# Earlier staging of the first quad's last down-projection rows, reordered final combine, and a chunk-grouped output layout

A Trainium2 kernel in raw Bass, reviewed for correctness before it was run.

## The reference

~~~python
import jax, jax.numpy as jnp
from jax import lax
import numpy as np
D_MODEL = 1024
BATCH = 1
SEQ = 256
DEPTH = 2
HEAD_DIM = 64
N_HEADS_SB = 8
N_HEADS_RET = 8
N_HEADS_SWA = 16
N_KV_SWA = 4
WINDOW = 128
Q_BLOCK = 128
RET_CHUNK = 128
ROPE_THETA = 10000.0
N_GROUPS = 4
EXPERTS_PER_GROUP = 8
N_EXPERTS = N_GROUPS * EXPERTS_PER_GROUP
TOP_K_IN_GROUP = 2
D_EXPERT = 512
MOE_BLOCK = 256
EPS = 1e-6
W_SB = N_HEADS_SB * HEAD_DIM
W_RET = N_HEADS_RET * HEAD_DIM
IN_AB = 3 * W_SB + 4 * W_RET
OUT_AB = W_SB + W_RET
W_Q_SWA = N_HEADS_SWA * HEAD_DIM
W_KV_SWA = N_KV_SWA * HEAD_DIM
IN_C = W_Q_SWA + 2 * W_KV_SWA
N_EVEN = (DEPTH + 1) // 2
N_ODD = DEPTH // 2
kernel_name = 'hybrid_sb_retnet_swa_hmoe'
def rms_norm(x, g):
    xf = x.astype(jnp.float32)
    y = xf * lax.rsqrt(jnp.mean(jnp.square(xf), axis=-1, keepdims=True) + EPS)
    return (y * g.astype(jnp.float32)).astype(x.dtype)
def rope_tables(seq):
    pos = jnp.arange(seq, dtype=jnp.float32)
    inv = ROPE_THETA ** (-jnp.arange(0, HEAD_DIM, 2, dtype=jnp.float32) / HEAD_DIM)
    ang = pos[:, None] * inv[None, :]
    return jnp.cos(ang), jnp.sin(ang)
def apply_rope(x, cos, sin):
    half = x.shape[-1] // 2
    xf = x.astype(jnp.float32)
    x1, x2 = xf[..., :half], xf[..., half:]
    c = cos[None, :, None, :]
    s = sin[None, :, None, :]
    return jnp.concatenate([x1 * c - x2 * s, x2 * c + x1 * s], axis=-1).astype(x.dtype)
def stick_breaking_attention(q, k, v):
    B, S, H, d = q.shape
    scale = d ** -0.5
    outs = []
    for start in range(0, S, Q_BLOCK):
        end = start + Q_BLOCK
        qb = q[:, start:end]
        kb = k[:, :end]
        vb = v[:, :end]
        z = jnp.einsum('bqhd,bkhd->bhqk', qb, kb).astype(jnp.float32) * scale
        qpos = start + jnp.arange(Q_BLOCK)
        kpos = jnp.arange(end)
        strict = kpos[None, :] < qpos[:, None]
        log_fail = jnp.where(strict, jax.nn.log_sigmoid(-z), 0.0)
        after = lax.cumsum(log_fail, axis=3, reverse=True) - log_fail
        w = jnp.where(strict, jnp.exp(jax.nn.log_sigmoid(z) + after), 0.0)
        outs.append(jnp.einsum('bhqk,bkhd->bqhd', w.astype(vb.dtype), vb))
    return jnp.concatenate(outs, axis=1)
def retention_chunkwise(q, k, v):
    B, S, H, d = q.shape
    C = RET_CHUNK
    n = S // C
    q = q.astype(jnp.float32)
    k = k.astype(jnp.float32) * (d ** -0.5)
    v = v.astype(jnp.float32)
    log_g = jnp.log(1.0 - 2.0 ** (-5.0 - jnp.arange(H, dtype=jnp.float32)))
    idx = jnp.arange(C, dtype=jnp.float32)
    diff = idx[:, None] - idx[None, :]
    decay_in = jnp.where(diff[None] >= 0, jnp.exp(log_g[:, None, None] * jnp.maximum(diff, 0.0)[None]), 0.0)
    xi = jnp.exp(log_g[:, None] * (idx[None, :] + 1.0))
    zeta = jnp.exp(log_g[:, None] * (C - 1.0 - idx[None, :]))
    g_chunk = jnp.exp(log_g * C)
    def to_chunks(t):
        return t.reshape(B, n, C, H, d).transpose(1, 0, 3, 2, 4)
    def step(R, inp):
        qi, ki, vi = inp
        inner = jnp.einsum('bhqd,bhkd->bhqk', qi, ki) * decay_in[None]
        o = jnp.einsum('bhqk,bhke->bhqe', inner, vi) + jnp.einsum('bhqd,bhde->bhqe', qi, R) * xi[None, :, :, None]
        R = R * g_chunk[None, :, None, None] + jnp.einsum('bhkd,bhke->bhde', ki * zeta[None, :, :, None], vi)
        return R, o
    R0 = jnp.zeros((B, H, d, d), jnp.float32)
    _, o = lax.scan(step, R0, (to_chunks(q), to_chunks(k), to_chunks(v)))
    return o.transpose(1, 0, 3, 2, 4).reshape(B, S, H, d)
def head_group_norm(y, gain):
    B, S, H, d = y.shape
    mu = jnp.mean(y, axis=-1, keepdims=True)
    var = jnp.mean(jnp.square(y - mu), axis=-1, keepdims=True)
    yn = (y - mu) * lax.rsqrt(var + EPS)
    return yn.reshape(B, S, H * d) * gain.astype(jnp.float32)
def sliding_window_gqa_sinks(q, k, v, sinks):
    B, S, Hq, d = q.shape
    Hkv = k.shape[2]
    G = Hq // Hkv
    W = WINDOW
    nb = S // W
    qb = q.reshape(B, nb, W, Hkv, G, d)
    def band(t):
        tp = jnp.pad(t, ((0, 0), (W, 0), (0, 0), (0, 0))).reshape(B, nb + 1, W, Hkv, d)
        return jnp.concatenate([tp[:, :-1], tp[:, 1:]], axis=2)
    kband, vband = band(k), band(v)
    s = jnp.einsum('bnqhgd,bnkhd->bnhgqk', qb, kband).astype(jnp.float32) * (d ** -0.5)
    qi = jnp.arange(W)[:, None]
    kj = jnp.arange(2 * W)[None, :]
    rel = qi + W - kj
    local = (rel >= 0) & (rel < W)
    blk = jnp.arange(nb)[:, None, None]
    valid = local[None] & ((blk > 0) | (kj[None] >= W))
    s = jnp.where(valid[None, :, None, None], s, -jnp.inf)
    sink = sinks.astype(jnp.float32).reshape(Hkv, G)[None, None, :, :, None, None]
    m = jnp.maximum(jnp.max(s, axis=-1, keepdims=True), sink)
    p = jnp.exp(s - m)
    p = p / (jnp.sum(p, axis=-1, keepdims=True) + jnp.exp(sink - m))
    o = jnp.einsum('bnhgqk,bnkhd->bnqhgd', p.astype(vband.dtype), vband)
    return o.reshape(B, S, Hq, d)
def mixer_ab(hn, w_in, gn_gain, w_out, cos, sin):
    B, S, _ = hn.shape
    proj = hn @ w_in
    cuts = list(np.cumsum([W_SB, W_SB, W_SB, W_RET, W_RET, W_RET])[:])
    qa, ka, va, qr, kr, vr, gr = jnp.split(proj, cuts, axis=-1)
    heads = lambda t, h: t.reshape(B, S, h, HEAD_DIM)
    a = stick_breaking_attention(heads(qa, N_HEADS_SB), heads(ka, N_HEADS_SB), heads(va, N_HEADS_SB))
    r = retention_chunkwise(apply_rope(heads(qr, N_HEADS_RET), cos, sin),
                            apply_rope(heads(kr, N_HEADS_RET), cos, sin),
                            heads(vr, N_HEADS_RET))
    r = head_group_norm(r, gn_gain) * jax.nn.silu(gr.astype(jnp.float32))
    cat = jnp.concatenate([a.reshape(B, S, W_SB), r.astype(a.dtype)], axis=-1)
    return cat @ w_out
def mixer_c(hn, w_in, b_in, sinks, w_out, b_out, cos, sin):
    B, S, _ = hn.shape
    proj = hn @ w_in + b_in
    q, k, v = jnp.split(proj, [W_Q_SWA, W_Q_SWA + W_KV_SWA], axis=-1)
    q = apply_rope(q.reshape(B, S, N_HEADS_SWA, HEAD_DIM), cos, sin)
    k = apply_rope(k.reshape(B, S, N_KV_SWA, HEAD_DIM), cos, sin)
    v = v.reshape(B, S, N_KV_SWA, HEAD_DIM)
    o = sliding_window_gqa_sinks(q, k, v, sinks)
    return o.reshape(B, S, W_Q_SWA) @ w_out + b_out
def hierarchical_moe(x, w_group, w_expert_router, w_gate, w_up, w_down):
    B, S, D = x.shape
    N = B * S
    M = MOE_BLOCK
    xf = x.reshape(N, D)
    group_probs = jax.nn.softmax((xf @ w_group).astype(jnp.float32), axis=-1)
    g_prob, g_idx = lax.top_k(group_probs, 1)
    e_logits = (xf @ w_expert_router).astype(jnp.float32).reshape(N, N_GROUPS, EXPERTS_PER_GROUP)
    e_logits = e_logits[jnp.arange(N), g_idx[:, 0]]
    e_prob, e_idx = lax.top_k(jax.nn.softmax(e_logits, axis=-1), TOP_K_IN_GROUP)
    e_prob = e_prob / jnp.sum(e_prob, axis=-1, keepdims=True)
    gate = (g_prob * e_prob).reshape(-1)
    eid = (g_idx * EXPERTS_PER_GROUP + e_idx).reshape(-1).astype(jnp.int32)
    tok = jnp.repeat(jnp.arange(N, dtype=jnp.int32), TOP_K_IN_GROUP)
    P = N * TOP_K_IN_GROUP
    order = jnp.argsort(eid)
    s_eid, s_tok, s_w = eid[order], tok[order], gate[order]
    counts = jnp.bincount(eid, length=N_EXPERTS).astype(jnp.int32)
    padded = ((counts + M - 1) // M) * M
    start = jnp.cumsum(counts) - counts
    pend = jnp.cumsum(padded)
    pstart = pend - padded
    dest = pstart[s_eid] + jnp.arange(P, dtype=jnp.int32) - start[s_eid]
    R = P + N_EXPERTS * M
    nblk = R // M
    row_tok = jnp.zeros((R,), jnp.int32).at[dest].set(s_tok)
    row_w = jnp.zeros((R,), s_w.dtype).at[dest].set(s_w)
    blk_exp = jnp.minimum(jnp.searchsorted(pend, jnp.arange(nblk, dtype=jnp.int32) * M, side='right'), N_EXPERTS - 1)
    xs = xf[row_tok].reshape(nblk, M, D)
    def expert_block(args):
        xb, e = args
        h = jax.nn.silu(xb @ w_gate[e]) * (xb @ w_up[e])
        return h @ w_down[e]
    ys = lax.map(expert_block, (xs, blk_exp)).reshape(R, D)
    y = jnp.zeros((N, D), ys.dtype).at[row_tok].add(ys * row_w[:, None].astype(ys.dtype))
    return y.reshape(B, S, D)
def setup_inputs(seed: int = 0) -> dict:
    key = jax.random.key(seed)
    ks = jax.random.split(key, 20)
    f32 = jnp.float32
    nrm = lambda k, shape, fan_in: jax.random.normal(k, shape, f32) * (fan_in ** -0.5)
    return {
        'x': jax.random.normal(ks[0], (BATCH, SEQ, D_MODEL), f32),
        'attn_norm_g': 1.0 + 0.02 * jax.random.normal(ks[1], (DEPTH, D_MODEL), f32),
        'ffn_norm_g': 1.0 + 0.02 * jax.random.normal(ks[2], (DEPTH, D_MODEL), f32),
        'w_in_ab': nrm(ks[3], (N_EVEN, D_MODEL, IN_AB), D_MODEL),
        'w_out_ab': nrm(ks[4], (N_EVEN, OUT_AB, D_MODEL), OUT_AB),
        'ret_gn_g': 1.0 + 0.02 * jax.random.normal(ks[5], (N_EVEN, W_RET), f32),
        'w_in_c': nrm(ks[6], (N_ODD, D_MODEL, IN_C), D_MODEL),
        'b_in_c': 0.02 * jax.random.normal(ks[7], (N_ODD, IN_C), f32),
        'sinks': 0.5 * jax.random.normal(ks[8], (N_ODD, N_HEADS_SWA), f32),
        'w_out_c': nrm(ks[9], (N_ODD, W_Q_SWA, D_MODEL), W_Q_SWA),
        'b_out_c': 0.02 * jax.random.normal(ks[10], (N_ODD, D_MODEL), f32),
        'w_group': nrm(ks[11], (DEPTH, D_MODEL, N_GROUPS), D_MODEL),
        'w_expert_router': nrm(ks[12], (DEPTH, D_MODEL, N_EXPERTS), D_MODEL),
        'w_gate': nrm(ks[13], (DEPTH, N_EXPERTS, D_MODEL, D_EXPERT), D_MODEL),
        'w_up': nrm(ks[14], (DEPTH, N_EXPERTS, D_MODEL, D_EXPERT), D_MODEL),
        'w_down': nrm(ks[15], (DEPTH, N_EXPERTS, D_EXPERT, D_MODEL), D_EXPERT),
        'final_norm_g': 1.0 + 0.02 * jax.random.normal(ks[16], (D_MODEL,), f32),
    }
def reference(x, attn_norm_g, ffn_norm_g, w_in_ab, w_out_ab, ret_gn_g, w_in_c, b_in_c, sinks,
              w_out_c, b_out_c, w_group, w_expert_router, w_gate, w_up, w_down, final_norm_g):
    S = x.shape[1]
    cos, sin = rope_tables(S)
    h = x
    for layer in range(DEPTH):
        i = layer // 2
        hn = rms_norm(h, attn_norm_g[layer])
        if layer % 2 == 0:
            mix = mixer_ab(hn, w_in_ab[i], ret_gn_g[i], w_out_ab[i], cos, sin)
        else:
            mix = mixer_c(hn, w_in_c[i], b_in_c[i], sinks[i], w_out_c[i], b_out_c[i], cos, sin)
        h = h + mix.astype(h.dtype)
        ff = hierarchical_moe(rms_norm(h, ffn_norm_g[layer]), w_group[layer], w_expert_router[layer],
                              w_gate[layer], w_up[layer], w_down[layer])
        h = h + ff.astype(h.dtype)
    return rms_norm(h, final_norm_g)
_drawn_inputs = setup_inputs
def setup_inputs(seed=0):
    import zlib
    import numpy as np
    out = dict(_drawn_inputs(seed))
    spreads = {}
    factors = {'sinks': 4.896, 'final_norm_g': 2.864}
    for name, (base, spread) in spreads.items():
        noise = np.random.default_rng([zlib.crc32(name.encode()), seed]).standard_normal(out[name].shape)
        drawn = base * np.exp(spread * noise) if base else spread * noise
        out[name] = __import__('jax').numpy.asarray(drawn.astype(out[name].dtype))
    for name, factor in factors.items():
        out[name] = (out[name] * factor).astype(out[name].dtype)
    return out
~~~

## The kernel before

This version passed the check below.

Parts that the change does not touch are left out, as marked.

~~~python
from contextlib import ExitStack
import numpy as np
import concourse.bass as bass
from concourse import mybir
F32 = mybir.dt.float32
I32 = mybir.dt.int32
ALU = mybir.AluOpType
ACT = mybir.ActivationFunctionType
AX_X = mybir.AxisListType.X
P = 128
D = 1024
S = 256
NB = S // P
KD = D // P
HD = 64
HALF = 512
DEPTH = 2
SB_HEADS = 8
SB_GROUPS = SB_HEADS // 2
RET_HEADS = 8
TRI = 384
AB_IN = 7
AB_UNITS = AB_IN + 2
SWA_HEADS = 16
KV_HEADS = 4
C_IN = 3
C_UNITS = C_IN + 2
C_COLS = [2 * HALF, 0, HALF]
C_CHUNKS = [0, 2, 4, 6, 1, 3, 5, 7]
C_LOW, C_HIGH = AB_UNITS + 1, AB_UNITS + 2
EXPERTS = 32
GROUPS = 4
PER_GROUP = EXPERTS // GROUPS
DE = 512
MH = DE // P
CAP = 32
QUAD = P // CAP
PASSES = S // CAP
QUADS = EXPERTS // QUAD
QUAD_UNITS = 3 * QUAD
ROUTER = GROUPS + EXPERTS
RING = 7
LOOP = 8
PARKED = 3
UNIT = 4096
SPARE = 4
HALF_UNIT = UNIT // 2
EARLY_LOADS = 1
EARLY_UPS = ({6: (0, 1)}, {4: (0, 2), 6: (1, 3)})
SECOND_QUAD = (1, 4)
PER_QUAD = 5
LOGIT_PITCH = 64
DESK = 2112
STORE = RING * UNIT + SPARE * UNIT + DESK
ARENA = STORE - RING * UNIT
EPS = 1e-6
BIG = 1e30
FAR = 1024
LEAST = float(np.finfo(np.float32).tiny)
NORMS = 2 * DEPTH + 1
EARLY = {"ident": 128, "before": 128, "neg_from": 128, "cos": NB * HD, "sin": NB * HD}
LATE = {"router": DEPTH * KD * ROUTER, "gn_gain": 4, "swa_mask": TRI, "slots": 2 * CAP, "ahead_of": PER_GROUP * PER_GROUP,
        "out_bias": KD}
def by_chunk(rows):
    return rows.reshape(-1, P, KD).transpose(1, 0, 2).reshape(P, -1)
def chunk_columns(w):
    return np.ascontiguousarray(w.reshape(D, P, KD).transpose(0, 2, 1).reshape(D, D))
def out_units_by_halves(w):
    return np.ascontiguousarray(w.reshape(2, 4, P, 2, HALF).transpose(0, 2, 3, 1, 4).reshape(2, P, UNIT))
def down_by_chunk(w):
    return np.ascontiguousarray(w.reshape(DEPTH, EXPERTS, DE, P, KD).swapaxes(3, 4).reshape(DEPTH, EXPERTS, DE, D))
def experts_aside(w):
    return np.ascontiguousarray(w.reshape(DEPTH, QUADS, QUAD, P, UNIT).swapaxes(2, 3))
def chunks_aside(w):
    return np.ascontiguousarray(w.reshape(DEPTH, QUADS, QUAD, P, KD, DE).transpose(0, 1, 3, 4, 2, 5))
def column_units(w, cols):
    return np.ascontiguousarray(np.stack([w[:, c:c + HALF].reshape(P, KD, HALF) for c in cols]))
def rotary_columns(w):
# ... lines 79 to 84 left out
def rope_by_feature():
    f32 = np.float32
    inv = f32(10000.0) ** (-np.arange(0, HD, 2, dtype=f32) / f32(HD))
    ang = np.arange(S, dtype=f32)[None, :] * np.tile(inv, P // (HD // 2))[:, None]
    return np.concatenate([np.cos(ang), np.sin(ang)], 1).astype(f32)
def tables(attn_norm_g, ffn_norm_g, final_norm_g, ret_gn_g, w_group, w_expert_router, b_out_c):
# ... lines 91 to 112 left out
    late = np.concatenate([router, gn_gain, swa, np.tile(row, (P, 1)), by_chunk(b_out_c)], 1)
    return gains.astype(f32), early.astype(f32), late.astype(f32), decay.reshape(P, -1).astype(f32)
def hybrid_trunk(nc, b_in_c, sinks, w_gate, w_up, w_down, xT, w_ab, w_c, wo_ab, wo_c, gain_table, early_table,
                 late_table, decay_table, rope_table, out):
    ctx = ExitStack()
    with ctx:
        ctx.enter_context(nc.allow_non_contiguous_dma(reason="rows of sinks and biases for every partition"))
        def sb(name, shape, dt=F32):
            return ctx.enter_context(nc.sbuf_tensor(name, shape, dt))
        def sem(name):
            return ctx.enter_context(nc.semaphore(name))
# ... lines 124 to 145 left out
        arena = store[:, RING * UNIT:STORE]
        def flat(v):
            return v.rearrange("p a b -> p (a b)")
        pos = [0]
# ... lines 150 to 163 left out
        DESK_END = UNIT + DESK
# ... lines 165 to 202 left out
        c_qT = [carve(4, S), hr[:].rearrange("p b k c -> p (b k c)")[:, 0:4 * S].rearrange("p (k n) -> p k n", k=4)]
        c_x_apart = carve(4, P)
        assert pos[0] <= spare(2) + UNIT
        x_sums[1] = (c_x_all, c_x_rest, c_x_high, c_x_apart)
        for u in (C_LOW, C_HIGH):
            w_mixed[u] = hr[:].rearrange("p b k c -> p (b k c)")[:, 4 * S:8 * S].rearrange("p (k n) -> p k n", k=4)
        pos[0] = spare(3)
        c_q, attT = carve(NB, D), carve(KD, S)
        pos[0] = UNIT
        pick, pick_w = carve(NB, P), carve(NB, P)
        e_h, e_hT = carve(DE), carve(MH, P)
        pick_wT = carve(S)
        assert pos[0] <= DESK_END
        e_y = hg[:].rearrange("p k n -> p (k n)")[:, 0:D].rearrange("p (k c) -> p k c", k=KD)
        xeT = hg[:].rearrange("p k n -> p (k n)")[:, D:D + KD * P].rearrange("p (k n) -> p k n", k=KD)
        early_rows = [flat(hT[:])[:, 0:D], flat(hT[:])[:, D:2 * D]]
        last_y = xeT.rearrange("p (e j) n -> p e j n", e=QUAD)
        last_wT = e_y.rearrange("p (e j) n -> p e (j n)", e=QUAD)
        squared = hr[:].rearrange("p b k c -> p (b k c)").rearrange("p (k n) -> p k n", k=KD)
        outT = squared
        spent = [0]
        def small(*shape):
            n = int(np.prod(shape))
            v = tmp[:, spent[0]:spent[0] + n]
            spent[0] += n
            if len(shape) == 2:
                v = v.rearrange("p (a b) -> p a b", a=shape[0])
            if len(shape) == 3:
                v = v.rearrange("p (a b c) -> p a b c", a=shape[0], b=shape[1])
            return v
        g_max, g_sum, e_first, e_second, e_ratio, e_den, gate1, gate2 = (small(NB) for _ in range(8))
# ... lines 234 to 255 left out
        bank = [ctx.enter_context(nc.psum_tensor(f"bank{i}", [P, HALF], F32)) for i in range(8)]
# ... lines 257 to 277 left out
        out_ready = sem("out_ready")
        out_done = sem("out_done")
        sevens = {n: sem("sevens_" + n) for n in ("w_turned", "product", "kept", "kept_last", "whole")}
        ab = {n: sem("ab_" + n) for n in (
# ... lines 282 to 285 left out
        cc = {n: sem("c_" + n) for n in (
            "used", "biased", "roped", "k_turned", "k", "q_turned", "q", "scores", "masked",
            "prob", "sink", "sink_exp", "inverse", "p_scaled", "p_turned", "pT_even", "pT_odd", "o", "att", "rows_used", "out")}
        parked = [sem(f"parked{i}") for i in range(PARKED)]
        once = {n: sem("routing_" + n) for n in (
            "logits", "gates", "pick_low", "second", "second_exp",
            "chosen", "ranked", "fullest", "fullest_row", "rounds")}
        early_up = [sem(f"early_up{j}") for j in range(2)]
        moe = []
        for l in range(DEPTH):
            m = {n: sem(f"m{l}_{n}") for n in (
                "gathered", "xe", "xe_high", "silu", "hidden", "h_turned", "hT", "low_used",
                "low_landed", "pickT", "pickT_sb", "y_low", "y_high", "pick", "pick_w", "used", "combined")}
            m["landed"] = [sem(f"m{l}_landed{i}") for i in range(LOOP)]
            moe.append(m)
        out_v = out.rearrange("(p k) n -> p k n", k=KD)
        FIRST_CHUNKS = [slice(0, 2), slice(2, 4), slice(4, KD)]
        wo_c_v = wo_c.rearrange("(u c p) n -> u p c n", u=2, p=P)
        H_BANKS = [0, 1, 2, 3]
        C_IN_BANKS = [[6, 7], [2, 3], [0, 1]]
        C_TURN_BANK, C_VALUE_BANK = 6, 7
        LAST_BANKS = [4, 5, 6, 7]
        LOGIT_BANK, SUM_BANK, FULLEST_BANK = 6, 7, 5
        RANKS, FULLEST, APART, SUMS = 2 * LOGIT_PITCH, 256, 384, 448
        def as_in(t):
            return t.rearrange("p (k n) -> p k n", k=KD)
        def as_out(t):
            return t.rearrange("p (c n) -> p c n", c=4)
        def home(s):
            return ring[:, s, :] if s < RING else arena[:, spare(s - RING):spare(s - RING) + UNIT]
        def homes(s, n):
            return store[:, s * UNIT:(s + n) * UNIT]
        def slot_in(s):
            return as_in(home(s))
        def slot_out(s):
            return as_out(home(s))
        def slot_halves(s):
            return home(s).rearrange("p (h c n) -> p h c n", h=2, c=4)
# ... lines 324 to 327 left out
        LOOP_SLOTS = [[3, 4, 5, 6, RING + 3, 0, 1, 2]] * DEPTH
        PARK_SLOTS = [RING, RING + 1, RING + 2]
        FIRST_RING = QUAD_UNITS - PARKED
# ... lines 331 to 372 left out
        SQUARES = [0, KD, 2 * KD, 2 * KD + KD // 2, 3 * KD + KD // 2]
        SCALED = SQUARES
        ACT_CHUNKS, DVE_CHUNKS = (0, 4, 1, 5), (2, 6, 3, 7)
        assert C_CHUNKS == [k for both in zip(ACT_CHUNKS, DVE_CHUNKS) for k in both]
        C_PIECES = [slice(0, 2), slice(2, 4), slice(4, KD)]
        ACT_LAST, DVE_LAST = (0, 4, 1, 5, 2, 6), (3, 7)
        FIRST_GATHERS = [((0,), 4), ((1,), 5), ((2,), 7), ((3,), 4), ((4, 5), 5), ((6, 7), 7)]
# ... lines 380 to 382 left out
        SEVENS = (2, 5, 6, C_LOW, C_HIGH)
        SEVEN_BANKS = {2: (0, 1, 3), 5: (2, 3, 1), 6: (0, 1, 2), C_LOW: (2, 3, 4), C_HIGH: (0, 1, 2)}
        PRODUCTS, TURNS, KEPT = 6, 3, 3
        LO, HI = slice(0, S), slice(S, HALF)
# ... lines 387 to 399 left out
        def _(sp):
            weights = (w_gate, w_up, w_down)
            def units(l, quad, j, n=1):
                kind, at = divmod(j, QUAD)
                return weights[kind][l, quad][:, at * UNIT:(at + n) * UNIT]
            def units_of(l, quad, j, n=1):
                kind, at = divmod(j, QUAD)
                return weights[kind][l, bass.ds(quad, 1)].rearrange("a p n -> p (a n)")[:, at * UNIT:(at + n) * UNIT]
            def load(l, quad, j, k):
                sp.dma_start(home(LOOP_SLOTS[l][k]), units(l, quad, j)).then_inc(moe[l]["landed"][k], 16)
            def first(l, j):
                load(l, 0, j, ring_place(0, j)[0])
            def part_of_up(l, j, lo, hi, last=False):
                k = ring_place(0, j)[0]
                sp.dma_start(home(LOOP_SLOTS[l][k])[:, lo:hi], units(l, 0, j)[:, lo:hi]).then_inc(
                    moe[l]["landed"][k] if last else early_up[EARLY_UPS[l][j][0]], 16)
            def park(l, n):
                sp.dma_start(home(PARK_SLOTS[n]), units(l, 0, 2 * QUAD + n)).then_inc(parked[n], 16)
            def experts(l):
                m = moe[l]
                last_rows = units(l, 0, QUAD_UNITS - 1)
                sp.wait_ge(once["logits"], l + 1)
                sp.wait_ge(h_put, KD * (l + 1))
                sp.dma_start(flat(hT[:]), last_rows[:, 0:HALF_UNIT]).then_inc(m["low_landed"], 16)
                sp.wait_ge(m["low_used"], 1)
                sp.dma_start(home(LOOP_SLOTS[l][0])[:, 0:HALF_UNIT], last_rows[:, HALF_UNIT:UNIT]).then_inc(m["landed"][0], 16)
                sp.wait_ge(m["low_used"], 2)
                k = ring_place((0, 0), 0)[0]
                sp.dma_start(home(LOOP_SLOTS[l][0])[:, HALF_UNIT:UNIT], units(l, 1, 0)[:, 0:HALF_UNIT]).then_inc(early_up[1], 16)
                sp.wait_ge(m["low_used"], 3)
                sp.dma_start(home(LOOP_SLOTS[l][k])[:, 0:HALF_UNIT], units(l, 1, 0)[:, HALF_UNIT:UNIT]).then_inc(m["landed"][k], 16)
                for j in range(1, QUAD_UNITS):
                    if j == 1:
                        sp.wait_ge(m["low_used"], 4)
                    elif j in (2, 3, 5, 7, 8, 10):
                        sp.wait_ge(m["used"], {2: 2, 3: 3, 5: 4, 7: 6, 8: 6, 10: 7}[j])
                    load(l, 1, j, ring_place((0, 0), j)[0])
                sp.wait_ge(once["rounds"], l + 1)
                last = sp.value_load(rounds[0:1, l, 1:2], min_val=QUADS - 1, max_val=QUADS * PASSES - 1)
                half = sp.value_load(rounds[0:1, l, 3:4], min_val=QUADS // 2 - 1, max_val=QUADS * PASSES // 2 - 1)
                def last_units(quad, k):
                    src = units_of(l, quad, QUAD_UNITS - 2, 2)
                    sp.dma_start(home(LOOP_SLOTS[l][k]), src[:, 0:UNIT]).then_inc(m["landed"][k], 16)
                    for lo, landed in ((0, m["low_landed"]), (HALF_UNIT, m["landed"][k + 1])):
                        sp.dma_start(home(LOOP_SLOTS[l][k + 1])[:, lo:lo + HALF_UNIT],
                                     src[:, UNIT + lo:UNIT + lo + HALF_UNIT]).then_inc(landed, 16)
                def quad(i, which):
                    sp.compute_val((i % QUADS) * (QUAD * D * DE) * 4)
                    for kind in range(3):
                        k = ring_place((which, 0), kind * QUAD)[0]
                        if which == 0 and kind == 2:
                            sp.wait_ge(m["used"], PER_QUAD * i + 1)
                            sp.dma_start(homes(LOOP_SLOTS[l][k], 2), units_of(l, i % QUADS, 2 * QUAD, 2)).then_inc(m["landed"][k], 16)
                            sp.wait_ge(m["used"], PER_QUAD * i + 2)
                            last_units(i % QUADS, k + 2)
                        elif which == 0 and kind == 1:
                            sp.wait_ge(m["used"], PER_QUAD * i)
                            for lead in (0, 2):
                                sp.dma_start(homes(LOOP_SLOTS[l][(k + lead) % LOOP], 2),
                                             units_of(l, i % QUADS, QUAD + lead, 2)).then_inc(m["landed"][(k + lead) % LOOP], 16)
                        else:
                            sp.wait_ge(m["used"], PER_QUAD * i + (-1, 0, 2)[kind])
                            sp.dma_start(homes(LOOP_SLOTS[l][k], QUAD), units_of(l, i % QUADS, kind * QUAD, QUAD)).then_inc(m["landed"][k], 16)
                with sp.Fori(1, half + 1) as t:
                    quad(2 * t, 1)
                    quad(2 * t + 1, 0)
                return last
            for j, ks in enumerate(FIRST_CHUNKS):
                sp.dma_start(hT[:, ks, :], xT[:, ks, :]).then_inc(x_in[j], 16)
                sp.dma_start(slot_in(0)[:, ks, :], w_ab[0][:, ks, :]).then_inc((*first_in, w_landed[0])[j], 16)
            for u in range(1, AB_UNITS):
# ... lines 471 to 475 left out
                else:
                    sp.dma_start(home(s), wo_ab[u - AB_IN]).then_inc(w_landed[s], 16)
            for j, u in ((7, 2), (0, 3), (1, 4), (2, 5), (3, 6)):
                sp.wait_ge(ab["used"], u + 1)
# ... lines 480 to 520 left out
            sp.wait_ge(cc["q_turned"], 2)
            part_of_up(1, 4, 0, HALF_UNIT)
            sp.wait_ge(cc["used"], C_UNITS - 1)
            first(1, 5)
            sp.wait_ge(cc["scores"], SWA_HEADS)
            park(1, 1)
            sp.wait_ge(cc["p_turned"], SWA_HEADS)
            park(1, 2)
            sp.wait_ge(cc["rows_used"], 1)
            part_of_up(1, 6, 0, HALF_UNIT)
            sp.wait_ge(cc["rows_used"], 2)
            part_of_up(1, 6, HALF_UNIT, HALF_UNIT + D)
            sp.wait_ge(cc["out"], KD)
            part_of_up(1, 4, HALF_UNIT, UNIT, last=True)
            part_of_up(1, 6, HALF_UNIT + D, UNIT, last=True)
            experts(1)
            for j in range(0, KD // 2, 2):
                sp.wait_ge(out_ready, j + 1)
                sp.dma_start(out_v[:, j:KD:4, :], outT[:, j:KD:4, :]).then_inc(out_done, 16)
            sp.wait_ge(out_done, 16 * (KD // 2))
        @block.gpsimd
        def _(pool):
            steps = [0]
            def link(op):
                steps[0] += 1
                op.then_inc(pool_step, 1)
                pool.wait_ge(pool_step, steps[0])
            link(pool.memset(minus_half[:], -0.5))
            pool.memset(ones[:], 1.0).then_inc(ones_set, 1)
            pool.memset(neg_ones[:], -1.0).then_inc(ones_set, 1)
            pool.memset(eps[:], EPS).then_inc(ones_set, 1)
            def inverse_rms(n):
                pool.wait_ge(ms_out, n + 1)
                pool.tensor_tensor(rstd[:, n, :], ms[:, n, :], minus_half[:, 0:NB], ALU.pow).then_inc(rooted, 1)
# ... lines 555 to 603 left out
        def _(act):
# ... lines 605 to 610 left out
            def scale_chunk(n, k):
                act.activation(hg[:, k, :], hT[:, k, :], ACT.Copy, scale=gains[:, n, k:k + 1]).then_inc(scaled, 1)
            def square_chunk(n, k):
                act.activation(squared[:, k, :], hT[:, k, :], ACT.Square, scale=D ** -0.5).then_inc(squares, 1)
            def wait_chunk(n, k):
                act.wait_ge(h_done, KD * (n // 2) + k + 1)
# ... lines 617 to 629 left out
            act.dma_start(late[:], late_table).then_inc(late_in, 16)
            act.dma_start(flat(r_rope), rope_table).then_inc(rope_in, 16)
            act.dma_start(flat(decay), decay_table).then_inc(decay_in, 16)
            def tokens_out(l):
                n = 2 * l + 1
                act.wait_ge(summed, n + 1)
                for high in range(2):
                    for b in range(NB):
                        act.wait_ge(hr_turned, 4 * l + 2 * high + b + 1)
                        act.activation(flat(hr[:, b, 4 * high:4 * high + 4, :]), hr_bank(b, high)[:], ACT.Copy).then_inc(hr_done, 1)
                act.wait_ge(ms_done, n + 1)
                act.activation(ms[:, n, :], bank[5][:, SUMS:SUMS + NB], ACT.Copy, bias=EPS).then_inc(ms_out, 1)
# ... lines 642 to 697 left out
            act.wait_ge(sevens["whole"], 3)
            act.activation(flat(r_gate), flat(r_gate), ACT.Silu).then_inc(ab["act_evac"], 1)
            for j in range(2):
                act.wait_ge(ab["ret_o"], 2 * j + 2)
                act.activation(flat(r_oT[:, 2 * j:2 * j + 2, :]), bank[4 + j][:], ACT.Copy).then_inc(ab["oT"], 1)
            act.activation(sink_neg[:, 0:1], ones[:, 0:1], ACT.Sqrt)
            for b in range(NB):
# ... lines 705 to 709 left out
            def experts(l):
                m = moe[l]
                for k in range(KD):
                    wait_chunk(2 * l + 1, k)
                    scale_chunk(2 * l + 1, k)
                    square_chunk(2 * l + 1, k)
                act.activation(chunk_of(H_BANKS, KD - 1), hT[:, KD - 1, :], ACT.Copy).then_inc(h_put, 1)
                tokens_out(l)
                def silu(i, first=False):
# ... lines 719 to 725 left out
                def copy_hidden(i):
                    act.wait_ge(m["h_turned"], i + 1)
                    act.activation(flat(e_hT), bank[6][:], ACT.Copy).then_inc(m["hT"], 1)
                def copy_high(i):
                    act.wait_ge(m["used"], PER_QUAD * i)
                    act.activation(flat(e_y[:, 4:8, :]), bank[5][:], ACT.Copy).then_inc(m["y_high"], 1)
                def copy_weights(i):
                    act.wait_ge(m["pickT"], i)
# ... lines 734 to 739 left out
                def take_high(i):
                    act.wait_ge(m["gathered"], 2 * i + 6)
                    act.activation(flat(xeT[:, 4:8, :]), bank[5][:], ACT.Copy).then_inc(m["xe_high"], 1)
                take_first(2)
                take_first(4)
# ... lines 745 to 773 left out
                for e in range(QUAD):
                    act.wait_ge(m["used"], PER_QUAD * (last + 1) + e)
                    act.activation(flat(last_y[:, e]), bank[LAST_BANKS[e]][:, 0:S], ACT.Copy).then_inc(m["y_high"], 1)
                    if l == DEPTH - 1 and e == 0:
                        act.activation(sink_neg[:, 0:1], ones[:, 0:1], ACT.Sqrt)
# ... lines 779 to 837 left out
                if pair == 3:
                    turn_in(cc["q_turned"], 2, c_qT[1], (4, 5), -(HD ** -0.5), cc["q"])
            copy_even(SWA_HEADS // 2 - 1)
            attended(SWA_HEADS // 2 - 1)
            experts(1)
            for k in ACT_LAST:
                square_out(k)
            scale_out(4, ACT_LAST[0])
            act.wait_ge(ones_set, 3)
            act.wait_ge(ms_done, NORMS)
            act.activation(sq_sum[:, 0:HD], bank[4][:, 0:HD], ACT.Sqrt, bias=eps[:, 0:1]).then_inc(ms_out, 1)
            for k in ACT_LAST[1:]:
                scale_out(4, k)
            for j in range(1, KD // 2, 2):
                act.wait_ge(out_ready, j + 1)
                act.dma_start(out_v[:, j:KD:4, :], outT[:, j:KD:4, :]).then_inc(out_done, 16)
        @block.tensor
        def _(pe):
            def turn(dst, src):
                return pe.transpose(dst, src, ident)
            def mean_squares(n, t):
                pe.wait_ge(summed, n + 1)
                if n == 0:
                    pe.wait_ge(ones_set, 1)
                for b in range(NB):
                    op = pe.matmul(t[:, SUMS + b:SUMS + b + 1], sq_sum[:, b * P:(b + 1) * P], ones[:, 0:1],
                                   start=(b == 0), stop=True, skip_group_check=True)
                op.then_inc(ms_done, 1)
            def spread_rms(n, t):
                pe.wait_ge(rooted, n + 1)
                for b in range(NB):
                    op = pe.matmul(t[:, b * P:(b + 1) * P], rstd[:, n, b:b + 1].broadcast_to([P, P]), ident,
                                   start=(b == 0), stop=True, skip_group_check=True)
                op.then_inc(spread_done, 1)
            def project(dst, unit, steps=range(NB * KD), chunks=range(KD)):
                for step in steps:
                    b, k = divmod(step, KD)
# ... lines 875 to 1040 left out
            def ret_values(pair):
# ... lines 1042 to 1050 left out
                op.then_inc(ab["ret_o"], 1)
            def out_proj(l, t, unit, part, steps=range(32)):
                for step in steps:
                    k, c = divmod(step, 4)
# ... lines 1055 to 1069 left out
            def turn_rows(l, high):
                pe.wait_ge(scaled, SCALED[2 * l + 1] + 4 * high + 4)
                for b in range(NB):
                    if high and b:
                        pe.wait_ge(hr_done, 8 * l + 1)
                    for k in range(4):
                        op = turn(of_block(hr_bank(b, high), k), hg[:, 4 * high + k, b * P:(b + 1) * P])
                    op.then_inc(hr_turned, 1)
            def out_proj_high(l, t, unit, done, chunks=range(4)):
                for k in range(KD):
                    if k >= 4:
# ... lines 1081 to 1124 left out
            def experts(l):
# ... lines 1126 to 1169 left out
                def four(place, kind, dst, lhsT, steps, cols, part=None):
# ... lines 1171 to 1173 left out
                    for s in range(QUAD if kind == 2 else 0):
# ... lines 1175 to 1178 left out
                        else:
                            k, loads = landing(place, j)
                            pe.wait_ge(m["landed"][k], 16 * loads)
                            unit[s] = slot_out(slot(j))
                    if place == 0 and kind == 2:
                        pe.wait_ge(m["low_landed"], 16 * EARLY_LOADS)
                    if place != 0 and place[0] == 0 and kind == 2:
                        pe.wait_ge(m["low_landed"], 16 * (place[1] + EARLY_LOADS))
                    for q in range(*(part or (steps,))):
                        c = QUAD * kind + q // 2
                        if kind < 2 and q % 2 == 0 and (singly(place) or q == 0 or q == 4 and kind == 1 and place[0] == 0):
                            k, loads = landing(place, c)
                            pe.wait_ge(m["landed"][k], 16 * loads)
                            if place != 0 and singly(place) and c == 0:
                                which, loads = SECOND_QUAD
                                pe.wait_ge(early_up[which], 16 * (loads if l else 1))
                            if place == 0 and c in EARLY_UPS[l]:
                                which, loads = EARLY_UPS[l][c]
                                pe.wait_ge(early_up[which], 16 * loads)
                        for s in range(QUAD):
                            rows = slice(s * CAP, (s + 1) * CAP)
                            if kind < 2:
                                half = home(slot(c))[:, q % 2 * HALF_UNIT:(q % 2 + 1) * HALF_UNIT]
                                if place != 0 and singly(place) and c == 0:
                                    half = (home(LOOP_SLOTS[l][0])[:, HALF_UNIT:UNIT], home(slot(0))[:, 0:HALF_UNIT])[q]
                                moving = half[:, s * DE:(s + 1) * DE]
                            elif place == 0 and s == QUAD - 1:
                                moving = (*early_rows, unit[s][:, 0, :], unit[s][:, 1, :])[q][:, cols]
                            else:
                                moving = unit[s][:, q, cols]
                            op = pe.matmul(dst[rows, :], lhsT[:, q, rows], moving,
                                           start=(q == 0), stop=(q == steps - 1))
                    return op
                def halves(place, kind, dst, ready=()):
                    for high in range(2):
                        for signal, count in ready[high:high + 1]:
                            pe.wait_ge(signal, count)
                        four(place, kind, dst, xeT, KD, slice(0, DE), part=(4 * high, 4 * high + 4)).then_inc(m["used"], 1)
                def turn_weights(i):
                    pe.wait_ge(m["pick_w"], i)
                    pe.wait_ge(m["hidden"], i)
                    for b in range(NB):
                        op = turn(of_block(bank[7], b), pick_w[:, b, :])
                    op.then_inc(m["pickT"], 1)
                def combine(i):
                    pe.wait_ge(m["y_low"], i)
                    pe.wait_ge(m["y_high"], i)
                    pe.wait_ge(m["pickT_sb"], i)
                    for k in range(KD):
                        pe.matmul(chunk_of(H_BANKS, k), e_y[:, k, :], pick_wT, start=False, stop=False,
                                  skip_group_check=True)
                def last_down(e, t):
                    k, loads = landing((0, t), 2 * QUAD + e)
                    unit = slot_out(LOOP_SLOTS[l][ring_place((0, 0), 2 * QUAD + e)[0]])
                    if e == QUAD - 1:
                        pe.wait_ge(m["low_landed"], 16 * (t + EARLY_LOADS))
                    else:
                        pe.wait_ge(m["landed"][k], 16 * loads)
                    if e == 0:
                        pe.wait_ge(m["pickT_sb"], n)
                    for q in range(MH):
                        if e == QUAD - 1 and q == MH // 2:
                            pe.wait_ge(m["landed"][k], 16 * loads)
                        by_strip = unit[:, q, :].rearrange("p (j s n) -> p s j n", j=2, s=QUAD)
                        for s in range(QUAD):
                            op = pe.matmul(bank[LAST_BANKS[e]][s * CAP:(s + 1) * CAP, 0:S], e_hT[:, q, e * CAP:(e + 1) * CAP],
                                           by_strip[:, s], start=(q == 0), stop=(q == MH - 1))
                    op.then_inc(m["used"], 1)
                def last_weights():
                    pe.wait_ge(m["pick_w"], n)
                    for e in range(QUAD):
                        for b in range(NB):
                            for s in range(QUAD):
                                op = pe.matmul(of_block(bank[4 + e // 2], 2 * (e % 2) + b)[s * CAP:(s + 1) * CAP, :],
                                               pick_w[:, b, e * CAP:(e + 1) * CAP], ident, start=True, stop=True)
                    op.then_inc(m["pickT"], 1)
                def last_combine(e):
                    pe.wait_ge(m["y_high"], n + e)
                    for j in range(2):
# ... lines 1258 to 1263 left out
                def quad(i, place, first=False, second=False, final=False):
# ... lines 1265 to 1278 left out
                    else:
                        pe.wait_ge(m["hT"], i)
                        halves(place, 0, bank[6], ready=((m["xe"], i + 3), (m["xe_high"], i + 3)))
                        pe.wait_ge(m["pickT_sb"], i)
# ... lines 1283 to 1290 left out
                        gather(i + 1)
                    pe.wait_ge(m["hidden"], i + 1)
                    for mh in range(MH):
                        op = turn(of_block(bank[6], mh), e_h.rearrange("t (p m) -> t m p", m=MH)[:, mh, :])
                    op.then_inc(m["h_turned"], 1)
                    if final:
                        stay_busy(7, ident, ones[:])
                    if second:
                        pe.wait_ge(h_put, KD * (l + 1))
                    if not first and not final:
                        combine(i)
                    pe.wait_ge(m["hT"], i + 1)
                    if final:
                        for e in range(QUAD):
                            last_down(e, half)
                            if e:
                                last_combine(e - 1)
                        last_combine(QUAD - 1)
                        return
                    pe.wait_ge(m["xe"], i + 4)
                    pe.wait_ge(m["xe_high"], i + 4)
                    four(place, 2, bank[4], e_hT, MH, slice(0, HALF))
                    four(place, 2, bank[5], e_hT, MH, slice(HALF, D)).then_inc(m["used"], 1)
                quad(0, 0, first=True)
                quad(1, (0, 0), second=True)
                pe.wait_ge(once["rounds"], l + 1)
                n = pe.value_load(rounds[0:1, l, 0:1], min_val=QUADS, max_val=QUADS * PASSES)
                last = pe.value_load(rounds[0:1, l, 1:2], min_val=QUADS - 1, max_val=QUADS * PASSES - 1)
                half = pe.value_load(rounds[0:1, l, 3:4], min_val=QUADS // 2 - 1, max_val=QUADS * PASSES // 2 - 1)
                quad(2, (1, 0))
                with pe.Fori(1, half) as t:
# ... lines 1322 to 1459 left out
        def _(dve):
# ... lines 1461 to 1649 left out
            def mixer_out(l, done):
                for k in range(KD):
                    dve.wait_ge(done, k + 1)
                    residual(k, H_BANKS, bias=l == 1)
                    if k < KD - 1:
                        dve.wait_ge(h_done, KD * l + k + 1)
                        dve.tensor_copy(chunk_of(H_BANKS, k), hT[:, k, :]).then_inc(h_put, 1)
            dve.wait_ge(late_in, 16)
            dve.scalar_tensor_tensor(out=ranker[:], in0=ident, scalar=float(FAR), in1=before, op0=ALU.mult, op1=ALU.add)
            mixer_out(0, ab["out"])
            def experts(l):
# ... lines 1661 to 1698 left out
                def take_first(part):
                    chunks, at = FIRST_GATHERS[part]
                    dve.wait_ge(m["gathered"], part + 1)
                    dve.tensor_copy(flat(xeT[:, chunks[0]:chunks[-1] + 1, :]), bank[at][:, 0:P * len(chunks)]).then_inc(m["xe"], 1)
                for b in range(NB):
                    dve.wait_ge(once["ranked"], NB * l + b + 1)
# ... lines 1705 to 1731 left out
                def take_low(i):
                    dve.wait_ge(m["gathered"], 2 * i + 5)
                    dve.tensor_copy(flat(xeT[:, 0:4, :]), bank[4][:]).then_inc(m["xe"], 1)
                def hidden(i, scale=None):
                    dve.wait_ge(m["silu"], i + 1)
# ... lines 1737 to 1742 left out
                def copy_low(i):
                    dve.wait_ge(m["used"], PER_QUAD * i)
                    dve.tensor_copy(flat(e_y[:, 0:4, :]), bank[4][:]).then_inc(m["y_low"], 1)
                dve.wait_ge(once["fullest_row"], l + 1)
                dve.tensor_copy(slot_rstd, bank[FULLEST_BANK][:, SUMS:SUMS + 1])
# ... lines 1748 to 1918 left out
            for j in range(4):
                if j < 3:
                    dve.wait_ge(scaled, SCALED[4] + 2 * j + 2)
                else:
                    dve.wait_ge(dve_step, steps[0])
                dve.tensor_tensor(outT[:, j:KD:4, :], hg[:, j:KD:4, :], by, ALU.mult).then_inc(out_ready, 1)
_INS = ["b_in_c", "sinks"]
_TABLED = ["attn_norm_g", "ffn_norm_g", "final_norm_g", "ret_gn_g", "w_group", "w_expert_router", "b_out_c"]
def kernel(**inputs):
    import concourse.bacc as bacc
    from concourse.bass_utils import run_bass_kernel_spmd
    nc = bacc.Bacc("TRN2", target_bir_lowering=False, num_devices=1, dynamic_dma_scratch_size=1024)
    arrays = {f"in_{name}": np.ascontiguousarray(inputs[name]) for name in _INS}
    for name in ("w_gate", "w_up"):
        arrays["in_" + name] = chunks_aside(np.asarray(inputs[name])).reshape(DEPTH, QUADS, P, QUAD * UNIT)
    arrays["in_w_down"] = experts_aside(down_by_chunk(np.asarray(inputs["w_down"]))).reshape(DEPTH, QUADS, P, QUAD * UNIT)
    arrays["xT"] = np.ascontiguousarray(np.asarray(inputs["x"])[0].T.reshape(P, KD, S))
    arrays["w_ab"] = column_units(rotary_columns(np.asarray(inputs["w_in_ab"])[0]), range(0, AB_IN * HALF, HALF))
    arrays["w_c"] = np.ascontiguousarray(column_units(np.asarray(inputs["w_in_c"])[0], C_COLS)[:, :, C_CHUNKS])
    arrays["wo_ab"], arrays["wo_c"] = (chunk_columns(np.asarray(inputs[n])[0]) for n in ("w_out_ab", "w_out_c"))
    arrays["wo_ab"] = out_units_by_halves(arrays["wo_ab"])
    arrays["gain_table"], arrays["early_table"], arrays["late_table"], arrays["decay_table"] = tables(
        *(np.asarray(inputs[name]) for name in _TABLED))
    arrays["rope_table"] = rope_by_feature()
    args = [nc.dram_tensor(name, a.shape, F32, kind="ExternalInput").ap() for name, a in arrays.items()]
    args.append(nc.dram_tensor("out", (D, S), F32, kind="ExternalOutput").ap())
    hybrid_trunk(nc, *args)
    out = run_bass_kernel_spmd(nc, [arrays], core_ids=[0]).results[0]["out"]
    return np.ascontiguousarray(np.asarray(out).T)[None]
~~~

## The change

The change brings another quarter of the first quad's last down-projection unit on chip early, placing it in the part of `hg` that `e_y` uses only later, so that less of that unit waits for a ring slot. In the final quad it moves the combine of expert 2 into the middle of expert 3's down product, to fill the wait for the second half of that unit. The output is stored so that each of the four final DMAs writes one contiguous run per partition, and the host undoes the order.

~~~diff
--- before.py
+++ after.py
@@ -44,9 +44,9 @@
 PARKED = 3
 UNIT = 4096
 SPARE = 4
 HALF_UNIT = UNIT // 2
-EARLY_LOADS = 1
+EARLY_LOADS = 2
 EARLY_UPS = ({6: (0, 1)}, {4: (0, 2), 6: (1, 3)})
 SECOND_QUAD = (1, 4)
 PER_QUAD = 5
 LOGIT_PITCH = 64
@@ -214,9 +214,9 @@
         pick_wT = carve(S)
         assert pos[0] <= DESK_END
         e_y = hg[:].rearrange("p k n -> p (k n)")[:, 0:D].rearrange("p (k c) -> p k c", k=KD)
         xeT = hg[:].rearrange("p k n -> p (k n)")[:, D:D + KD * P].rearrange("p (k n) -> p k n", k=KD)
-        early_rows = [flat(hT[:])[:, 0:D], flat(hT[:])[:, D:2 * D]]
+        early_rows = [flat(hT[:])[:, 0:D], flat(hT[:])[:, D:2 * D], flat(e_y)]
         last_y = xeT.rearrange("p (e j) n -> p e j n", e=QUAD)
         last_wT = e_y.rearrange("p (e j) n -> p e (j n)", e=QUAD)
         squared = hr[:].rearrange("p b k c -> p (b k c)").rearrange("p (k n) -> p k n", k=KD)
         outT = squared
@@ -297,9 +297,9 @@
                 "gathered", "xe", "xe_high", "silu", "hidden", "h_turned", "hT", "low_used",
                 "low_landed", "pickT", "pickT_sb", "y_low", "y_high", "pick", "pick_w", "used", "combined")}
             m["landed"] = [sem(f"m{l}_landed{i}") for i in range(LOOP)]
             moe.append(m)
-        out_v = out.rearrange("(p k) n -> p k n", k=KD)
+        out_v = out.rearrange("p (k n) -> p k n", k=KD)
         FIRST_CHUNKS = [slice(0, 2), slice(2, 4), slice(4, KD)]
         wo_c_v = wo_c.rearrange("(u c p) n -> u p c n", u=2, p=P)
         H_BANKS = [0, 1, 2, 3]
         C_IN_BANKS = [[6, 7], [2, 3], [0, 1]]
@@ -420,10 +420,12 @@
                 last_rows = units(l, 0, QUAD_UNITS - 1)
                 sp.wait_ge(once["logits"], l + 1)
                 sp.wait_ge(h_put, KD * (l + 1))
                 sp.dma_start(flat(hT[:]), last_rows[:, 0:HALF_UNIT]).then_inc(m["low_landed"], 16)
+                sp.wait_ge(hr_turned, 4 * l + NB)
+                sp.dma_start(early_rows[2], last_rows[:, HALF_UNIT:HALF_UNIT + D]).then_inc(m["low_landed"], 16)
                 sp.wait_ge(m["low_used"], 1)
-                sp.dma_start(home(LOOP_SLOTS[l][0])[:, 0:HALF_UNIT], last_rows[:, HALF_UNIT:UNIT]).then_inc(m["landed"][0], 16)
+                sp.dma_start(home(LOOP_SLOTS[l][0])[:, 0:D], last_rows[:, HALF_UNIT + D:UNIT]).then_inc(m["landed"][0], 16)
                 sp.wait_ge(m["low_used"], 2)
                 k = ring_place((0, 0), 0)[0]
                 sp.dma_start(home(LOOP_SLOTS[l][0])[:, HALF_UNIT:UNIT], units(l, 1, 0)[:, 0:HALF_UNIT]).then_inc(early_up[1], 16)
                 sp.wait_ge(m["low_used"], 3)
@@ -535,9 +537,9 @@
             part_of_up(1, 6, HALF_UNIT + D, UNIT, last=True)
             experts(1)
             for j in range(0, KD // 2, 2):
                 sp.wait_ge(out_ready, j + 1)
-                sp.dma_start(out_v[:, j:KD:4, :], outT[:, j:KD:4, :]).then_inc(out_done, 16)
+                sp.dma_start(out_v[:, 2 * j:2 * j + 2, :], outT[:, j:KD:4, :]).then_inc(out_done, 16)
             sp.wait_ge(out_done, 16 * (KD // 2))
         @block.gpsimd
         def _(pool):
             steps = [0]
@@ -849,9 +851,9 @@
             for k in ACT_LAST[1:]:
                 scale_out(4, k)
             for j in range(1, KD // 2, 2):
                 act.wait_ge(out_ready, j + 1)
-                act.dma_start(out_v[:, j:KD:4, :], outT[:, j:KD:4, :]).then_inc(out_done, 16)
+                act.dma_start(out_v[:, 2 * j:2 * j + 2, :], outT[:, j:KD:4, :]).then_inc(out_done, 16)
         @block.tensor
         def _(pe):
             def turn(dst, src):
                 return pe.transpose(dst, src, ident)
@@ -1202,9 +1204,9 @@
                                 if place != 0 and singly(place) and c == 0:
                                     half = (home(LOOP_SLOTS[l][0])[:, HALF_UNIT:UNIT], home(slot(0))[:, 0:HALF_UNIT])[q]
                                 moving = half[:, s * DE:(s + 1) * DE]
                             elif place == 0 and s == QUAD - 1:
-                                moving = (*early_rows, unit[s][:, 0, :], unit[s][:, 1, :])[q][:, cols]
+                                moving = (*early_rows, unit[s][:, 0, :])[q][:, cols]
                             else:
                                 moving = unit[s][:, q, cols]
                             op = pe.matmul(dst[rows, :], lhsT[:, q, rows], moving,
                                            start=(q == 0), stop=(q == steps - 1))
@@ -1237,8 +1239,9 @@
                     if e == 0:
                         pe.wait_ge(m["pickT_sb"], n)
                     for q in range(MH):
                         if e == QUAD - 1 and q == MH // 2:
+                            last_combine(e - 1)
                             pe.wait_ge(m["landed"][k], 16 * loads)
                         by_strip = unit[:, q, :].rearrange("p (j s n) -> p s j n", j=2, s=QUAD)
                         for s in range(QUAD):
                             op = pe.matmul(bank[LAST_BANKS[e]][s * CAP:(s + 1) * CAP, 0:S], e_hT[:, q, e * CAP:(e + 1) * CAP],
@@ -1302,9 +1305,9 @@
                     pe.wait_ge(m["hT"], i + 1)
                     if final:
                         for e in range(QUAD):
                             last_down(e, half)
-                            if e:
+                            if 0 < e < QUAD - 1:
                                 last_combine(e - 1)
                         last_combine(QUAD - 1)
                         return
                     pe.wait_ge(m["xe"], i + 4)
@@ -1940,8 +1943,9 @@
     arrays["gain_table"], arrays["early_table"], arrays["late_table"], arrays["decay_table"] = tables(
         *(np.asarray(inputs[name]) for name in _TABLED))
     arrays["rope_table"] = rope_by_feature()
     args = [nc.dram_tensor(name, a.shape, F32, kind="ExternalInput").ap() for name, a in arrays.items()]
-    args.append(nc.dram_tensor("out", (D, S), F32, kind="ExternalOutput").ap())
+    args.append(nc.dram_tensor("out", (P, KD * S), F32, kind="ExternalOutput").ap())
     hybrid_trunk(nc, *args)
     out = run_bass_kernel_spmd(nc, [arrays], core_ids=[0]).results[0]["out"]
-    return np.ascontiguousarray(np.asarray(out).T)[None]
+    out = np.asarray(out).reshape(P, 4, 2, S).swapaxes(1, 2).reshape(D, S)
+    return np.ascontiguousarray(out.T)[None]
~~~

## The check

The check is the build for the chip, then a run in the instruction-level simulator with its race detector on. The run must end, and the outputs must be finite and agree with the reference within bounds. The ways it can end:

A. it passes
B. a data race: two accesses to the same memory (SBUF, PSUM or DRAM) that nothing orders, a PSUM bank conflict among them
C. a semaphore race: a wait that different increments can meet, or an increment or clear that is not ordered with a wait and can change what the wait sees
D. deadlock or hang: instructions wait on each other for ever, whether the build finds the cycle, the simulator stops, or the run times out
E. NaN or inf turns up in an output or on the way
F. wrong values: finite, but they differ from the reference by more than the check allows
G. a read of memory that was never written or still holds another tile's data, or an access out of bounds
H. the build refuses the kernel: no space, an operand or instruction that the hardware rules do not allow, or a check of the builder such as low-precision accumulation
I. the chip stops the program with an error

## The review, before the run

**The new write into `e_y` (most risk).** `early_rows[2]` is `flat(e_y)`, which is `hg` columns 0:1024, that is, chunks 0 to 3 of the scaled activations.
- The earlier writer is ACT in `scale_chunk`.
- The visible reader is PE in `turn_rows(l, 0)`, which takes `hg[:, 4 * high + k, ...]`. It increments `hr_turned` once per block, so the low half ends at 4l+2. SP waits `hr_turned, 4 * l + NB`, which is 4l+2.
- `turn_rows(l, 1)` reads only chunks 4 to 7. ACT's writes are ordered through `scaled`, then PE, then `hr_turned`.
- If the router matmuls read `hg`, the earlier `sp.wait_ge(once["logits"], l + 1)` covers them.

**How long the rows stay valid.** The next writers of `e_y` are `copy_low(1)` and `copy_high(1)`, which wait `used` >= 5. The fifth increment of quad 0 sits on the bank 5 down product, after both column halves have read `early_rows[2]`. `xeT` is `hg` columns 1024:2048 and does not overlap. `last_wT` belongs to the final quad.

**Indices.**
- The unit has four row groups of 1024. Groups 0 and 1 go to `hT`. Group 2 is `HALF_UNIT:HALF_UNIT + D`, and group 3 is `HALF_UNIT + D:UNIT`, written to columns 0:D.
- PE uses `(*early_rows, unit[s][:, 0, :])[q]`, four entries in that order.
- Columns D:2D of that slot are now simply unused. The slot's `low_used` and `landed[0]` protocol is unchanged.

**Counts on `low_landed`.**
- Two early DMAs give 32, and place 0 waits 16*2. As "DMA: Bandwidth & Descriptors" in the Trainium skill warns, a partial count over two transfers in flight proves nothing. Here the wait demands the full total.
- The next increment comes in the loop at i = 3, behind `used` >= 17, so it cannot stand in for an early one.
- Place (0,t) waits 16*(t+2), and SP issues one further load per t from 1 to `half`. The final wait is 16*(half+2), equal to the total.

**Deadlock.** SP's new wait depends on `turn_rows`. PE must run that before any gather, and so before the gate product whose `low_used` SP waits for next. No cycle was found.

**Final combine.**
- The order was down 0, 1, combine 0, down 2, combine 1, down 3, combine 2, combine 3. Combine 2 now falls between q=1 and q=2 of down 3, and `0 < e < QUAD - 1` removes the duplicate.
- It waits `y_high` >= n+2. There are n-1 ordinary copies, so ACT's copy of expert 2 makes exactly n+2.
- ACT waits for `used` at 5(last+1)+2, which `last_down(2)` has already issued. ACT needs nothing from the rest of down 3.
- Down 3 holds an open group in bank 7 while the combine accumulates into the H banks. Per "PSUM — Partial Sum Buffer", a starting matmul clears bits only in its own bank, so bank 7's sums survive. H-bank order is unchanged, so numerics are too.
- `last_combine` is defined before `quad` runs, and `op` is local to each function.

**Output.**
- Position 2j+i of `out_v` receives chunk j+4i. The host reshapes to (P, 4, 2, S) and swaps axes 1 and 2, giving row 8p+4i+j, the original feature.
- j = 0, 2 on SP and 1, 3 on ACT cover all eight positions. `out_done` still reaches 64.

**Build.** Both sides of each changed DMA match: [P, 1024] for the row loads, [P, 2, 256] for the output. No extra memory is carved and no semaphore is added.

**Least trust.** The place is `hg` chunks 0 to 3 just after `hr_turned` reaches 4l+2. A reader or scratch alias in the omitted routing code would race with the new DMA. Every alias shown near `e_y` is accounted for, and nothing shown uses the region in that window.

Chances: A 0.88, B 0.05, C 0.01, D 0.02, E 0.005, F 0.02, G 0.005, H 0.01, I 0.00.

Forecast: A

## The result

The version passed the check. It also gave the right result on a Trainium2 chip.

## Which parts matter

Each of these was run through the same check:

- the change without its part at lines 48 to 48 (from `EARLY_LOADS = 1`) of the kernel before: failed with a data race ("RaceCondition: Single-core race (core 0) / READ(store) without proper synchronization with prior op WRITE(store) that updates m0_low_landed to 80, but this READ only waited on m0_low_landed >= 64. The prior op is SDMA packets on HWDGE queue of SP (qSPDynamicHW) engines 0,1,2,3,4,5,6,7,8,9,10,11,12,13,14,15 (#70 on engine 0). / Prior Instruction I-198 :  SP DMACopy out=[dt.float32@store_set+28672:[[47168, 128], [1, 2048]], R64[SP_bcreg0_lo:SP_bcreg0_hi]] in=[dt.float32@in_w_down_set:R[SP_tmp_196][[16384, 128], [1, 2048]], R64[SP_bcreg0_lo:SP_bcreg0_hi]] q")
- the change without its part at lines 424 to 539 (from `sp.wait_ge(m["low_used"], 1)`) of the kernel before: deadlocked ("DeadlockException: Deadlock detected! / simulate(): machine quiescent with 43 timeline(s) still parked — deadlock: /   core 0 I-112: parked on SemWait { wait: SyncWait { sync_type: semaphore, id: 221, ant_name: Some("m0_used"), wait_mode: sem_ge_imm, wait_value: Some(6), wait_reg: None }, receive_overhead_ns: 0 }")
- the change without its part at lines 853 to 853 (from `act.dma_start(out_v[:, j:KD:4, :], outT[:, j:KD:4, :]).then_inc(out_do`) of the kernel before: failed with a data race ("RaceCondition: Single-core race (core 0) / WRITE(out) without proper synchronization with prior op WRITE(out) that updates out_done to 16, but this WRITE only waited on out_done >= 0. Both are SDMA packets (numbered per (queue, engine) ring, over the whole run, in the order their producers registered them): prior is packets on HWDGE queue of SP (qSPDynamicHW) engines 0,1,2,3,4,5,6,7,8,9,10,11,12,13,14,15 (#141 on engine 0); current is packets on HWDGE queue of Activation (qActDynamicHW) engines 0,1,2,3,4,5,6,7,8,9,10,11,12,13,14,15 (#5 on engine 0): diff")

## Why

**Early rows in `e_y`.** The new DMA writes `flat(e_y)`, which is `hg` columns 0:1024, the first four scaled chunks.
- ACT writes them in `scale_chunk`. The printed PE reader is `turn_rows(l, 0)`, which waits for `scaled` and increments `hr_turned` twice. Each layer adds four, so `sp.wait_ge(hr_turned, 4 * l + NB)` asks for 2 in layer 0 and 6 in layer 1, exactly the end of the low half.
- A wait of `4 * l` could let the rows land on chunks not yet turned, unless the earlier `logits` wait already covers the turn; PE's order of the two is not printed (not run; no run drops this wait alone).
- The next writers, `copy_low(1)` and `copy_high(1)`, wait for `used` >= 5. That increment sits on the bank 5 down product, after both column halves have read `early_rows[2]`.

**The count on `low_landed`.** With `EARLY_LOADS = 2`, trip t's first half brings the count to 16*(t+2), and PE waits for that number.
- With the constant left at 1, the run failed: the write "updates m0_low_landed to 80, but this READ only waited on m0_low_landed >= 64".
- 64 is 16*(3+1), so t = 3. 80 is two early loads plus three loop loads. Every wait in the loop is then one load behind.
- A likely reason that smaller t was not reported: `four` also waits for `landed` of the other half, issued later on the same SP queue. By the Trainium skill's "DMA: Bandwidth & Descriptors", an engine's semaphore write lands only after its earlier writes.
- `last_down(QUAD - 1, t)` guards the first half with `low_landed` alone and waits for `landed` only at `q == MH // 2`. `half` is at least 3, so t = 3 fits the final quad if `half` was 3. The value of `half` is not printed, so this stays an inference.

**The loads that feed the count.** The second run lacked the new wait and DMA, the shortened `landed[0]` DMA and the changed SP output DMA.
- In SP's code, one early load gives 16. The unrolled loads follow, with a wait for `used` >= 6 at `j == 7`. Only later, in the `Fori`, does `last_units` increment `low_landed` again.
- In PE's code, quad 0's down product waits for `low_landed` >= 32 and gives the fifth `used`. Quad 1's gate product gives the sixth.
- So PE needs an increment that lies behind SP's wait, and SP needs an increment that lies behind PE's wait. The tool shows the waiter as `m0_used` with `wait_value: Some(6)`. PE's own parked line is not printed.

**Output positions.** SP now writes positions 0, 1 and 4, 5; ACT writes 2, 3 and 6, 7.
- With ACT's old slice `j:KD:4`, its first DMA writes 1 and 5. SP's `j = 0` DMA also writes 1, and nothing orders the two.
- The run reported that overlap as "WRITE(out) without proper synchronization with prior op WRITE(out)". Positions 2 and 6 would also have stayed unwritten; the run stopped before that could show.
- On the host, `reshape(P, 4, 2, S).swapaxes(1, 2)` sends position 2j+i back to chunk 4i+j, the order before the change.

**Moved combine.** `last_combine(2)` waits for `y_high` >= n+2.
- The n-1 ordinary copies plus those of experts 0, 1 and 2 make n+2. The third of these waits for `used` >= 5*(last+1)+2, which `last_down(2)` has already produced.
- Moving `last_combine(3)` to the same point would wait on a copy that needs the end of `last_down(3)` (not run).
- Bank 7's open group and the H banks are separate, so the partial sums survive.

**Not settled.** No run isolates the combine move, the `hr_turned` wait or the host reshape; only the passing run covers them.

## On a chip

This version also gave the right result on a Trainium2 chip, so the pass is backed there, as the stated result shows. What stays open is other data, since the trip counts come from `rounds` as the code shows, and other timings of the DMAs; nothing shown covers more inputs or repeated runs. No speed figure is shown either.

## The review in hindsight

The forecast of A was right. The deciding step was tying the new write into `hg` to `hr_turned` 4l+2 at its start and to `used` >= 5 at its end.

The count on `low_landed` was also worked out for every trip: "Place (0,t) waits 16*(t+2), and SP issues one further load per t from 1 to `half`." The run with `EARLY_LOADS = 1` confirms that this constant carries the order: it failed at 64 against 80, the t = 3 pair of that formula.

The caution about a partial count was spent on place 0, with two loads in flight. The reported failure lies at t = 3. There, if it is the final quad, `last_down` has `low_landed` as the only guard of the first half. The review did not say which waits had a second guard; that affects the emphasis and not the verdict.

That the DMAs of SP and ACT "cover all eight positions" is the property that the third run broke, by leaving ACT on the old slice. The deadlock line looked only at the new `hr_turned` wait. The second run shows another dependency of the same area: PE's raised total must be met by SP before `used` >= 6. The review's count of two early DMAs, giving 32, had covered that.

## What to carry to other kernels

When a change adds a load to a semaphore that a loop goes on counting, move the loads and the base of every later wait together: a base left too low raced, and a base raised without its load deadlocked. Work out the wait and the total for the last trip, and look for the place where that semaphore is the only guard. When two engines share an output, list the positions each one writes under the new layout; changing the slice on one engine only made two unordered writes to the same bytes.
